# A change to a kernel

A Trainium2 kernel in Tile. Each change is traced through the code before it is run; then its result is given, and at the end why.

## The inputs

From the reference program:

~~~python
D_MODEL = 2048
BATCH = 1
SEQ = 256
DEPTH = 1
CHUNK = 64
Q_BLOCK = 128
ATT_HEADS = 4
ATT_HEAD_DIM = 128
ATT_V_DIM = 2 * ATT_HEAD_DIM
ATT_WIDTH = ATT_HEADS * ATT_V_DIM
ROPE_THETA = 10000.0
CONV_CH = D_MODEL - ATT_WIDTH
CONV_WIDTH = 31
QK_COLS = ATT_HEADS * 2 * ATT_HEAD_DIM
IN_COLS = 2 * QK_COLS + ATT_WIDTH + 2 * CONV_CH
MIX_WIDTH = ATT_WIDTH + CONV_CH
FFN_HIDDEN = int(math.ceil(8 * D_MODEL / 3 / 256) * 256)
EPS = 1e-6
LN_EPS = 1e-5
kernel_name = "hybrid_diffattn_conformerconv_block"
_drawn_inputs = setup_inputs
def setup_inputs(seed: int = 0) -> dict:
    key = jax.random.key(seed)
    ks = jax.random.split(key, 20)
    f32 = jnp.float32
    L = DEPTH
    d = ATT_HEAD_DIM
    nrm = lambda k, shape, s: jax.random.normal(k, shape, f32) * s
    return {
        "x": jax.random.normal(ks[0], (BATCH, SEQ, D_MODEL), f32),
        "norm1_g": 1.0 + nrm(ks[1], (L, D_MODEL), 0.02),
        "w_in": nrm(ks[2], (L, D_MODEL, IN_COLS), D_MODEL ** -0.5),
        "q_norm_g": 1.0 + nrm(ks[3], (L, d), 0.02),
        "k_norm_g": 1.0 + nrm(ks[4], (L, d), 0.02),
        "lambda_q1": nrm(ks[5], (L, d), 0.1),
        "lambda_k1": nrm(ks[6], (L, d), 0.1),
        "lambda_q2": nrm(ks[7], (L, d), 0.1),
        "lambda_k2": nrm(ks[8], (L, d), 0.1),
        "subln_g": 1.0 + nrm(ks[9], (L, ATT_V_DIM), 0.02),
        "conv_w": nrm(ks[10], (L, CONV_WIDTH, 1, CONV_CH), CONV_WIDTH ** -0.5),
        "conv_b": nrm(ks[11], (L, CONV_CH), 0.02),
        "conv_ln_g": 1.0 + nrm(ks[12], (L, CONV_CH), 0.02),
        "conv_ln_b": nrm(ks[13], (L, CONV_CH), 0.02),
        "w_out": nrm(ks[14], (L, MIX_WIDTH, D_MODEL), MIX_WIDTH ** -0.5),
        "norm2_g": 1.0 + nrm(ks[15], (L, D_MODEL), 0.02),
        "w_gate": nrm(ks[16], (L, D_MODEL, FFN_HIDDEN), D_MODEL ** -0.5),
        "w_up": nrm(ks[17], (L, D_MODEL, FFN_HIDDEN), D_MODEL ** -0.5),
        "w_down": nrm(ks[18], (L, FFN_HIDDEN, D_MODEL), FFN_HIDDEN ** -0.5),
    }
def setup_inputs(seed=0):
    import zlib
    import numpy as np
    out = dict(_drawn_inputs(seed))
    spreads = {}
    factors = {'norm1_g': 2.857,
     'q_norm_g': 5.88,
     'k_norm_g': 5.66,
     'lambda_k2': 3.823,
     'subln_g': 5.333,
     'conv_b': 3.369,
     'conv_ln_g': 6.362,
     'conv_ln_b': 7.004,
     'norm2_g': 4.373}
    for name, (base, spread) in spreads.items():
        noise = np.random.default_rng([zlib.crc32(name.encode()), seed]).standard_normal(out[name].shape)
        drawn = base * np.exp(spread * noise) if base else spread * noise
        out[name] = __import__('jax').numpy.asarray(drawn.astype(out[name].dtype))
    for name, factor in factors.items():
        out[name] = (out[name] * factor).astype(out[name].dtype)
    return out
~~~

## The kernel

This version passes the check below. Parts that the changes do not touch are left out, as marked.

~~~python
import math
from collections import deque
from contextlib import ExitStack
import numpy as np
import concourse.bass as bass
import concourse.tile as tile
from concourse import mybir
from concourse.masks import make_identity
from concourse._compat import with_exitstack
F32 = mybir.dt.float32
F32R = mybir.dt.float32r
AF = mybir.ActivationFunctionType
ALU = mybir.AluOpType
AX = mybir.AxisListType
P = 128
D = 2048
S = 256
NM = S // P
CHUNK = 64
H = 4
DH = 128
E = 2 * DH
CC = 1024
NCT = CC // P
W = 31
FF = 5632
KD = D // P
N = 512
LINE = 128
EDGE = 320
EPS = 1e-6
LN_EPS = 1e-5
LAMBDA_INIT = 0.8 - 0.6 * math.exp(0.0)
THETA = 10000.0
MASKED = -1.0e30
ROWS = (("norm1_g", "g1", KD), ("norm2_g", "g2", KD), ("subln_g", "sg", 2),
        ("conv_b", "cb", NCT), ("conv_ln_g", "lg", NCT), ("conv_ln_b", "lb", NCT))
VECS = ("q_norm_g", "k_norm_g", "lambda_q1", "lambda_k1", "lambda_q2", "lambda_k2")
NR = sum(n for _, _, n in ROWS)
AT = {key: sum(n for _, _, n in ROWS[:i]) for i, (_, key, _) in enumerate(ROWS)}
NK = 2
WARM = 17
NARROW = 2
WIDE = 4
XLOADS = {0: range(0, 1), 2: range(1, 2), 4: range(2, 4), 6: range(4, 8), 8: range(8, 12), 10: range(12, 16)}
XSQUARES = 4
XWHOLE = 40
OPENING = 2 * NARROW + WIDE - NARROW + (KD - WIDE) // NK
CONV_TILES = 2
AHEAD = 2
RAW_BUFS = 5
AUX = 4
LAG = (1, 3, 3)
COPY_LAG = 2
HL_BUFS = 3
KTILE_US = 1.335
TAP_US = 0.396
CHAIN_US = 0.127
LO_US = 0.568
FGROUPS = (4, 4, 3)
HK = KD // 2
NS = 4
REST = [k for k in range(KD) if k % HK >= NS]
TWOS = [tuple(REST[i : i + 2]) for i in range(0, len(REST), 2)]
BY_DMA = dict(g=TWOS[:2], u=TWOS[1::2])
ORDER = "sggsggsuusuu"
ORDERS = {0: "gugsgsgsusuu", 1: "gsggsgsuusuu"}
HD = N // P
NDS = (4, 4, 3)
PASS_PAIRS = ((4, 4), (4, 4), (2, 3))
DORDERS = {4: (ORDER, ORDER), 3: ("gguusggsuu", "gsgsgsuuu")}
HD_LAG = 3
DOWN_BY_DMA = {4: (dict(g=(0, 1), u=(1,)),) * 2, 3: (dict(g=(), u=()), dict(g=(0, 1), u=()))}
Q1, Q6, Q7, Q5, Q2, Q4, Q3, QX = range(8)
PRODUCTS = ((Q6, 5, 1), (Q7, 6, 2), (Q5, 4, 3), (Q4, 3, 0), (Q1, 0, 5), (Q2, 1, 6), (Q3, 2, 4))
SUMMED = 4
HI_AHEAD, LO_AHEAD = 3, 2
PAIR_BUFS = 2
SILU_LAG = 1
FIRSTS = [sum(FGROUPS[: g + 1]) for g in range(len(FGROUPS))]
def rope_constants():
    inv = np.float32(THETA) ** (-np.arange(0, DH, 2, dtype=np.float32) / np.float32(DH))
    ang = np.arange(S, dtype=np.float32)[:, None] * inv[None, :].astype(np.float32)
    c, s = np.cos(ang), np.sin(ang)
    return np.ascontiguousarray(
        np.stack([np.concatenate([c, c], -1), np.concatenate([-s, s], -1)], 1).astype(np.float32)
    )
def w_in_columns():
    q, k, v, a, g = (np.arange(1024) + 1024 * i for i in range(5))
    c = CONV_TILES * P
    conv = [part[i : i + c] for i in range(0, CC, c) for part in (g, a)]
    return np.concatenate([*conv, k[:N], q[:N], k[N:], q[N:], v])
@with_exitstack
def tile_block(
    ctx: ExitStack,
    tc: tile.TileContext,
    x, xt, w_in, conv_w, w_out, w_gate, w_up, w_down, gains, vecs, rope, out,
):
    nc = tc.nc
    PSUM = bass.MemoryType.PSUM
    act, dve, pool, pe, sp = nc.scalar, nc.vector, nc.gpsimd, nc.tensor, nc.sync
    const = ctx.enter_context(tc.tile_pool(name="const", bufs=1))
    lhs = ctx.enter_context(tc.tile_pool(name="lhs", bufs=KD // 2))
    wp = ctx.enter_context(tc.tile_pool(name="wp", bufs=4))
    early = ctx.enter_context(tc.tile_pool(name="early", bufs=2))
    prestack, keepstack = ExitStack(), ExitStack()
    ctx.enter_context(tc.tile_pool(name="edge", bufs=1, side="right")).tile([P, EDGE // 4], F32, tag="edge", name="edge")
    keep = keepstack.enter_context(tc.tile_pool(name="keep", bufs=1, side="right"))
    small = keepstack.enter_context(tc.tile_pool(name="small", bufs=4, side="right"))
    pre = prestack.enter_context(tc.tile_pool(name="pre", bufs=2))
    acc_ps = ctx.enter_context(tc.tile_pool(name="acc", bufs=4, space=PSUM))
    aux_ps = ctx.enter_context(tc.tile_pool(name="aux", bufs=AUX, space=PSUM))
    h = [keep.tile([P, D], F32, tag=f"h{m}", name=f"h{m}") for m in range(NM)]
    away = ctx.enter_context(tc.tile_pool(name="away", bufs=1, space=bass.MemoryType.DRAM))
    hd = [away.tile([P, D], F32, tag=f"hd{m}", name=f"hd{m}") for m in range(NM)]
    ident = const.tile([P, P], F32, tag="ident", name="ident")
    make_identity(nc, ident)
    neghalf = const.tile([P, 8], F32, tag="neghalf", name="neghalf")
    pool.memset(neghalf, -0.5)
    def warm_up(n):
        warm = aux_ps.tile([P, N], F32, tag="aux", name="ps_warm")
        for _ in range(n):
            pe.transpose(warm[:, :P], ident, ident)
    warm_up(WARM)
    cols = const.tile([P, NR], F32, tag="cols", name="cols")
    act.dma_start(out=cols, in_=gains)
    act.copy(small.tile([P, 8], F32, tag="rsq", name="first"), neghalf)
    def col(key, k):
        return cols[:, AT[key] + k : AT[key] + k + 1]
    cw = pre.tile([P, LINE * 2], F32, tag="cw", name="cw", bufs=1)[:, : NCT * W].rearrange("p (c w) -> p c w", c=NCT)
    gcs = {}
    neg_lam = const.tile([P, 1], F32, tag="neg_lam", name="neg_lam")
    rt = pre.tile([P, NM, 2, DH], F32, tag="vb", name="rt")
    gb = pre.tile([P, 2, DH], F32, tag="att", name="gb", bufs=4)
    lamv = pre.tile([P, 4, DH], F32, tag="vc", name="lamv")
    def late_loads():
        sp.dma_start(out=cw.rearrange("p c w -> p (c w)"), in_=conv_w)
        for t, v in ((gb, vecs[:2]), (lamv, vecs[2:])):
            sp.dma_start(out=t, in_=v.rearrange("(o v) d -> o v d", o=1).to_broadcast(list(t.shape)))
        for m in range(NM):
            sp.dma_start(out=rt[:, m], in_=rope[m * P : (m + 1) * P])
    def late_constants():
# ... lines 143 to 147 left out
        for i, key in enumerate("qk"):
            for m in range(NM):
                t = pre.tile([P, 2, DH], F32, tag=f"gcs{key}{m}", name=f"gcs{key}{m}", bufs=1)
# ... lines 151 to 154 left out
        lp = pre.tile([P, 2, DH], F32, tag="att", name="lp", bufs=4)
# ... lines 156 to 159 left out
    ls = const.tile([P, 2], F32, tag="ls", name="ls")
    def negative_lambda():
        le = const.tile([P, 2], F32, tag="le", name="le")
        act.activation(le, ls, AF.Exp)
        pool.tensor_tensor(neg_lam, le[:, 1:2], le[:, 0:1], ALU.subtract)
        pool.tensor_scalar(neg_lam, neg_lam, 1.0, -LAMBDA_INIT, ALU.mult, ALU.add)
    def rsqrt_mean(dst, ss, n, eps):
        k = dst.shape[-1]
        t = small.tile([P, 8], F32, tag="rsq", name="rsq")
        pool.tensor_scalar(t[:, :k], ss, 1.0 / n, eps, ALU.mult, ALU.add)
        pool.tensor_tensor(dst, t[:, :k], neghalf[:, :k], ALU.pow)
    halves = {}
    def lhs_pair(pfx, k):
        if k % 2 == 0:
            halves[pfx] = lhs_two(pfx, k)
        return tuple(t[:, k % 2, :] for t in halves[pfx])
    def lhs_two(pfx, k):
        return tuple(lhs.tile([P, 2, S], F32R, tag=f"l{x}", name=f"{pfx}{x}{k}") for x in ("hi", "lo"))
    def split_scaled(pair, src, scale):
        hi, lo = pair
        act.activation(hi, src, AF.Copy, scale=scale)
        dve.scalar_tensor_tensor(lo, src, scale, hi.bitcast(F32), ALU.mult, ALU.subtract)
    running = []
    def start(gen):
        running.append(gen)
    def resume():
        chunks_done[0] += 1
        for g in list(running):
            if next(g, StopIteration) is StopIteration:
                running.remove(g)
    def lag(n):
        for _ in range(n):
            yield
    held = [0]
    def room(n, hold=0):
        while held[0] + n > AUX:
            yield
        held[0] += hold
    side = []
    credit = [0.0]
    turn = [0]
    def spend(us):
        credit[0] -= us
    def run_side():
        credit[0] = min(credit[0] + KTILE_US, KTILE_US)
        while side and credit[0] > 0:
            side_step()
    def side_step():
        two = side[:2]
        turn[0] += 1
        q = two[turn[0] % len(two)]
        spend(TAP_US if len(two) > 1 else TAP_US + CHAIN_US)
        q.popleft()()
        if not q:
            side.remove(q)
    chunks = []
    before = {}
    def block(w, cols, ks, xs, done=None, bkey=None, first=True, last=True, spare=False, cuts=()):
        ks = list(ks)
        cols = [(cols, N)] if isinstance(cols, int) else cols
# ... lines 220 to 231 left out
    def load_chunk(c):
        view = lambda t: t.rearrange("p (k n) -> p k n", n=c["width"])[:, : c["nk"]]
        c["view"] = view
        if c.get("spare_raw"):
            c["raw"] = view(early.tile([P, 4 * N], F32, tag="wb", name="raw")[:, : NK * N])
        else:
            c["raw"] = view(wp.tile([P, NK * N], F32, tag="raw", name="raw", bufs=RAW_BUFS))
        o = 0
        rows = c["w"].rearrange("(k p) n -> p k n", p=P)
        for col, n in c["cols"]:
            sp.dma_start(out=c["raw"][:, :, o : o + n], in_=rows[:, c["rows"], col : col + n])
            o += n
    def round_chunk(c):
        c["hi"] = c["view"](wp.tile([P, NK * N], F32R, tag="whi", name="whi", bufs=HL_BUFS))
        act.copy(c["hi"], c["raw"])
        if c["by_dma"]:
            c["lo"] = c["view"](wp.tile([P, NK * N], F32R, tag="wlo", name="wlo", bufs=HL_BUFS))
            act.activation(c["lo"], c["raw"], AF.Copy, scale=-1.0)
            pool.dma_start(out=c["lo"], in_=c["raw"].bitcast(F32R), accum_op=ALU.add)
    def split_chunk(c):
        if not c["by_dma"]:
            c["lo"] = c["view"](wp.tile([P, NK * N], F32R, tag="wlo", name="wlo", bufs=HL_BUFS))
            dve.tensor_tensor(c["lo"], c["raw"], c["hi"].bitcast(F32), ALU.subtract)
            spend(LO_US * c["nk"] * c["width"] / N)
    def operand(xs, k):
        while (pair := xs(k)) is None:
            while side:
                side_step()
            resume()
        return pair
    accs = {}
    def multiply(c):
        hi, lo = c["hi"], c["lo"]
        key = c["bkey"]
        if c["first"]:
            if c["spare"]:
                while held[0] + NM > AUX:
                    resume()
                held[0] += NM
                accs[key] = [aux_ps.tile([P, N], F32, tag="aux", name="acc") for _ in range(NM)]
            else:
                accs[key] = [acc_ps.tile([P, N], F32, tag="acc", name="acc") for _ in range(NM)]
# ... lines 274 to 276 left out
        def first_half(m, j):
            ms = slice(m * P, (m + 1) * P)
            xhi, xlo = operand(c["xs"], c["k0"] + j)
            pe.matmul(ps[m], xhi[:, ms], hi[:, j, :], start=c["first"] and j == 0, stop=False)
            pe.matmul(ps[m], xlo[:, ms], hi[:, j, :], start=False, stop=False)
        def second_half(m, j):
            ms = slice(m * P, (m + 1) * P)
            xhi, _ = operand(c["xs"], c["k0"] + j)
            pe.matmul(ps[m], xhi[:, ms], lo[:, j, :], start=False, stop=c["last"] and j == nk - 1)
        if c is chunks[-1]:
            for m in range(NM):
                for half in (first_half, second_half):
                    for j in range(nk):
                        half(m, j)
        else:
            for j in range(nk):
                for m in range(NM):
                    first_half(m, j)
            resume()
            run_side()
            for m in range(NM):
                for j in range(nk):
                    second_half(m, j)
        resume()
        run_side()
        if c["done"]:
            start(c["done"](ps))
    def multiply_wide(c):
# ... lines 305 to 307 left out
        for ps, ms, cs in outs:
            pe.matmul(ps, xhi[:, ms], c["hi"][:, 0, cs], start=False, stop=False)
            pe.matmul(ps, xlo[:, ms], c["hi"][:, 0, cs], start=False, stop=False)
        resume()
        run_side()
        for ps, ms, cs in outs:
            pe.matmul(ps, xhi[:, ms], c["lo"][:, 0, cs], start=False, stop=False)
        resume()
        run_side()
    def run_chunks():
        n = len(chunks)
        i = j = 0
        pairs = [k for k in range(n) if chunks[k].get("kind") == "s"]
        raws = [k for k in range(n) if chunks[k].get("kind") != "s" and not chunks[k].get("spare_raw")]
        loaded, split = set(), set()
        def load(k):
            if k not in loaded:
                loaded.add(k)
                if k in before:
                    before[k]()
                chunks[k]["load" if chunks[k].get("kind") != "s" else "fetch"](chunks[k])
        def split_next():
            chunks[j]["split"](chunks[j])
            split.add(j)
        ahead = [[k for k in which if k >= pairs[2]] for which in (raws, pairs)]
        place = [{k: a for a, k in enumerate(which)} for which in (raws, pairs)]
        def freed(side, t):
            which, bufs = ((raws, RAW_BUFS), (pairs, PAIR_BUFS))[side]
            if not ahead[side] or pairs[2] - 1 not in loaded:
                return None
            k = which[place[side][ahead[side][0]] - bufs]
            return k if k in split and (t >= k or not chunks[k]["by_dma"]) else None
        def load_freed(t):
            while True:
                ready = [(k, side) for side in range(2) if (k := freed(side, t)) is not None]
                if not ready:
                    return
                load(ahead[min(ready)[1]].pop(0))
        for t in range(n):
            hi_lead, lo_lead = lead(t)
            while j < min(i, t + 1 + lo_lead):
                split_next()
                j += 1
            load_freed(t)
            while i < min(n, t + 1 + hi_lead):
                load(i)
                for which in ahead:
                    if i in which:
                        which.remove(i)
                chunks[i]["round"](chunks[i])
                i += 1
                if hi_lead == lo_lead:
                    split_next()
                    j += 1
            while j < min(n, t + 1 + lo_lead):
                split_next()
                j += 1
            load_freed(t)
            chunks[t]["multiply"](chunks[t])
            if chunks[t].get("prompt") and chunks[t]["done"]:
                resume()
        while running:
            resume()
    xT = {}
    rstd1s = const.tile([P, NM], F32, tag="rstd1", name="rstd1")
    rstd1 = [rstd1s[:, m : m + 1] for m in range(NM)]
    eps1s = const.tile([P, NM], F32, tag="eps1", name="eps1")
    eps1 = [eps1s[:, m : m + 1] for m in range(NM)]
    def square_sum(src, accum, **kw):
        junk = keep.tile([P, N], F32, tag="junk", name="junk")
        act.activation(junk[:, : src.shape[-1]], src, AF.Square, accum_out=accum, **kw)
    qkT = {key: pre.tile([P, 2 * H, S], F32, tag=f"{key}T", name=f"{key}T", bufs=1) for key in "qk"}
    def x_load(ks):
        half = qkT["qk"[ks[0] // 8]]
        sp.dma_start(out=half[:, ks[0] % 8 : ks[-1] % 8 + 1, :], in_=xt[:, ks[0] : ks[-1] + 1, :])
    def x_split(ks):
        for k in ks:
            xT[k] = lhs_pair("x", k)
            split_scaled(xT[k], qkT["qk"[k // 8]][:, k % 8, :], col("g1", k))
    def x_square(n):
        part = lambda i: qkT["qk"[i // 2]][:, i % 2 * XSQUARES : (i % 2 + 1) * XSQUARES, :]
        act.activation(part(n), part(n), AF.Square)
        if n:
            dve.tensor_tensor(part(0), part(0), part(n), ALU.add)
    def x_norm():
        for n in range(KD // XSQUARES):
            while len(xT) < (n + 1) * XSQUARES:
                yield
            x_square(n)
# ... lines 397 to 402 left out
        ps = aux_ps.tile([P, N], F32, tag="aux", name="ps_n")
        for m in range(NM):
            pe.matmul(ps[:, m : m + 1], sq[:, 0, m * P : (m + 1) * P], neghalf[:, :1], start=True, stop=True)
        yield
        ss = small.tile([P, NM], F32, tag="ss1", name="ss1")
        act.copy(ss, ps[:, :NM])
        act.activation(small.tile([P, 8], F32, tag="first", name="first"), neghalf, AF.Sigmoid)
        rsqrt_mean(rstd1s, ss, -D / 2, EPS)
        pool.tensor_scalar(eps1s, ss, -2.0 * EPS / D, EPS * EPS, ALU.mult, ALU.add)
        yield
        normed.append(True)
    normed = []
    chunks_done = [0]
    NB = N // P
    HN = N // 2
    UP = NB * (S + W - 1)
    upad = [pre.tile([P, -(-UP // LINE) * LINE], F32, tag=f"upad{b}", name=f"upad{b}", bufs=1)[:, :UP].rearrange(
# ... lines 420 to 422 left out
    y = pre.tile([P, NCT, S], F32, tag="y", name="y", bufs=1)
    def glu_done(c0, nct, ps):
        w = nct * P
        while not normed:
            yield
        yield
        sig = []
        for m in range(NM):
            sig.append(pre.tile([P, HN], F32, tag="p1", name="sig"))
# ... lines 432 to 434 left out
        for m in range(NM):
            u = pre.tile([P, HN], F32, tag="wt", name="u", bufs=4)
# ... lines 437 to 443 left out
        pt = aux_ps.tile([P, 2, S], F32, tag="aux", name="ps_u")
# ... lines 445 to 454 left out
    def tap(k, ct):
        src = upad[ct // NB][:, ct % NB, k : k + S]
        wk = cw[:, ct, k : k + 1]
        dve.scalar_tensor_tensor(y[:, ct, :], src, wk, y[:, ct, :], ALU.mult, ALU.add)
        if k == W - 1:
            tapped[ct // NB] += 1
            if tapped[ct // NB] == NB:
                start(conv_back(ct // NB))
    tapped = [0, 0]
    ytok = {}
    stats = [small.tile([P, 2, dve.BN_STATS_DIM], F32, tag=f"stats{m}", name=f"stats{m}", bufs=1) for m in range(NM)]
    mixc = {}
    mixa = {}
    def conv_back(b):
# ... lines 469 to 471 left out
        for m in range(NM):
            pt = aux_ps.tile([P, N], F32, tag="aux", name="ps_y")
# ... lines 474 to 489 left out
        act.activation(small.tile([P, 8], F32, tag="rsq", name="first"), neghalf, AF.Silu)
        mv = small.tile([P, NM, 2], F32, tag="mv", name="mv")
        for m in range(NM):
            dve.bn_aggr(mv[:, m, :], stats[m].rearrange("p a b -> p (a b)"))
        lnr = small.tile([P, NM], F32, tag="lnr", name="lnr")
        rsqrt_mean(lnr, mv[:, :, 1], 1.0, LN_EPS)
        lnb = small.tile([P, NM], F32, tag="lnb", name="lnb")
# ... lines 497 to 504 left out
        for b in range(2):
            for t in range(NB // 2):
                yield from room(1)
                pt = aux_ps.tile([P, 2, S], F32, tag="aux", name="ps_ln")
# ... lines 509 to 512 left out
                for j in range(2):
                    ct = b * NB + 2 * t + j
                    z = pre.tile([P, S], F32, tag="p1", name="z")
                    act.activation(z, pt[:, j, :], AF.Silu, bias=col("lb", ct), scale=col("lg", ct))
                    hi = keep.tile([P, S], F32R, tag="mchi", name=f"mchi{ct}", bufs=NCT)
                    lo = keep.tile([P, S], F32R, tag="mclo", name=f"mclo{ct}", bufs=NCT)
# ... lines 519 to 523 left out
    v_sb = [pre.tile([P, H * E], F32, tag=f"v{m}", name=f"v{m}", bufs=1) for m in range(NM)]
# ... lines 525 to 538 left out
    def qk_rows(key, b, m, ps):
        G = N // DH
        spend(1.65)
        ss = small.tile([P, G], F32, tag="ssq", name="ssq")
        for j in range(G):
            square_sum(ps[:, j * DH : (j + 1) * DH], ss[:, j : j + 1], scale=DH ** -0.5)
        f = small.tile([P, G], F32, tag="f" + key, name="f" + key, bufs=4)
# ... lines 546 to 550 left out
        t1 = pre.tile([P, G, DH], F32, tag="vb", name="t1")
        t2 = pre.tile([P, G, DH], F32, tag="vc", name="t2")
        tab = gcs[key, m]
        hd = DH // 2
        raw = ps.rearrange("p (g d) -> p g d", g=G)
# ... lines 556 to 566 left out
        pt = aux_ps.tile([P, G, P], F32, tag="aux", name="ps_qk")
# ... lines 568 to 575 left out
    eps_s = small.tile([P, H, NM], F32, tag="eps_s", name="eps_s", bufs=1)
    def attend_scores(hd):
# ... lines 578 to 580 left out
        for m in range(NM):
            L = (m + 1) * P
            sc = aux_ps.tile([P, 2, S], F32, tag="aux", name="ps_s")
# ... lines 584 to 590 left out
        for m in range(NM):
            L = (m + 1) * P
            sc = scs[m]
            dve.memset(sc[:CHUNK, :, L - CHUNK : L], MASKED)
            nmx = small.tile([P, 2], F32, tag="nmx", name="nmx")
# ... lines 596 to 602 left out
        for m in range(NM):
            L = (m + 1) * P
            pr = pre.tile([P, 2, S], F32, tag="pr", name="pr", bufs=4)
            sm = small.tile([P, 2], F32, tag="sm", name="sm")
# ... lines 607 to 614 left out
        for m in range(NM):
            L = (m + 1) * P
            r = small.tile([P, 1], F32, tag="r", name="r")
            c = small.tile([P, 1], F32, tag="a1", name="c")
            dve.reciprocal(r, sms[m][:, 1:2])
            dve.scalar_tensor_tensor(c, sms[m][:, 0:1], neg_lam, r, ALU.mult, ALU.mult)
            wt = pre.tile([P, S], F32, tag="wt", name="wt", bufs=4)
# ... lines 622 to 628 left out
        pt = aux_ps.tile([P, 3, P], F32, tag="aux", name="ps_wt")
# ... lines 630 to 635 left out
    def v_done(b, ps):
        yield
        for m in range(NM):
            act.activation(v_sb[m][:, b * N : (b + 1) * N], ps[m], AF.Copy, scale=rstd1[m])
        yield
        for hd in (2 * b, 2 * b + 1):
            start(attend_values(hd))
            yield
    def attend_values(hd):
        while hd not in wTs:
# ... lines 646 to 649 left out
        o = aux_ps.tile([P, NM, E], F32, tag="aux", name="ps_o")
# ... lines 651 to 655 left out
        ss = small.tile([P, NM], F32, tag="sso", name="sso")
        for m in range(NM):
            square_sum(o[:, m, :], ss[:, m : m + 1], scale=E ** -0.5)
        r = small.tile([P, NM], F32, tag="ro", name="ro")
# ... lines 660 to 662 left out
        for m in range(NM):
            at_ = pre.tile([P, E], F32, tag="att", name="att", bufs=4)
# ... lines 665 to 669 left out
        pt = aux_ps.tile([P, 2, S], F32, tag="aux", name="ps_at")
# ... lines 671 to 673 left out
        for e in range(2):
            mixa[2 * hd + e] = lhs_pair("a", 2 * hd + e) if hd >= 2 else tuple(
                keep.tile([P, S], F32R, tag=t, name=t, bufs=4) for t in ("mahi", "malo"))
            act.activation(mixa[2 * hd + e][0], pt[:, e, :], AF.Copy, scale=col("sg", e))
        for e in range(2):
            hi, lo = mixa[2 * hd + e]
            dve.scalar_tensor_tensor(lo, pt[:, e, :], col("sg", e), hi.bitcast(F32), ALU.mult, ALU.subtract)
        spend(-0.9)
    ss2 = [const.tile([P, 4], F32, tag=f"ss2_{m}", name=f"ss2_{m}") for m in range(NM)]
    rstd2s = const.tile([P, NM], F32, tag="rstd2", name="rstd2")
    rstd2 = [rstd2s[:, m : m + 1] for m in range(NM)]
    def h_squares(n, cs):
        for m in range(NM):
            square_sum(h[m][:, cs], ss2[m][:, n : n + 1])
            pool.dma_start(out=hd[m][:, cs], in_=h[m][:, cs])
    def out_done(n, ps):
        if not n:
            prestack.close()
            ffn["pool"] = fp = ctx.enter_context(tc.tile_pool(name="ffn", bufs=1))
            ffn["rows"] = fp.tile([P, 2, NS, S], F32, tag="wh", name="hn", bufs=2)
            for t in ("chi", "clo"):
                ffn[t] = fp.tile([P, len(REST), S], F32R, tag=t, name=t)
# ... lines 696 to 700 left out
        if n == D // N - 1:
            h_squares(n, cs)
            yield
            ss = small.tile([P, NM], F32, tag="ssh", name="ssh")
# ... lines 705 to 709 left out
        for t in range(0, N // P, 2):
            k = n * (N // P) + t
            yield from room(1)
            pt = aux_ps.tile([P, 2, S], F32, tag="aux", name="ps_h")
# ... lines 714 to 716 left out
            if k % HK < NS:
                rows = ffn["rows"][:, k // HK, k % HK : k % HK + 2, :]
                for i in range(2):
                    act.activation(rows[:, i, :], pt[:, i, :], AF.Copy, scale=col("g2", k + i))
            else:
                a = REST.index(k)
                hi, lo = (ffn[x][:, a : a + 2, :] for x in ("chi", "clo"))
                for i in range(2):
                    act.activation(hi[:, i, :], pt[:, i, :], AF.Copy, scale=col("g2", k + i))
                for i in range(2):
                    dve.scalar_tensor_tensor(lo[:, i, :], pt[:, i, :], col("g2", k + i), hi[:, i, :].bitcast(F32),
                                             ALU.mult, ALU.subtract)
                    plain[k + i] = (hi[:, i, :], lo[:, i, :])
            yield
        if n < D // N - 1:
            h_squares(n, cs)
        if n == HK * P // N:
            yield
            start(make_forms())
        if n == D // N - 1:
            yield
            yield
            keepstack.close()
            ffn["late"] = ctx.enter_context(tc.tile_pool(name="late", bufs=1, side="right"))
    ffn = {}
    plain = {}
    actT = {}
    def transposed(j, aa):
        last = j + 1 in FIRSTS and NDS[group_of(j)[0]] < HD
        b = j - group_of(j)[1]
        for t in range(N // P // 2):
            pool_, tag = (acc_ps, "acc") if last else (aux_ps, "aux")
            pt = pool_.tile([P, 2, S], F32, tag=tag, name="ps_a")
# ... lines 750 to 755 left out
            if b < 2 and 2 * t < nd:
                if not b and not t:
                    raw_act[g] = ffn["late"].tile([P, 2, nd, S], F32, tag="draw", name="raw_act")
                end = min(2 * t + 2, nd)
                act.copy(raw_act[g][:, b, 2 * t : end, :], pt[:, : end - 2 * t])
                if 2 * t + 2 <= PASS_PAIRS[g][0]:
                    yield from lag(3 if last else 6)
                if b and end == nd:
                    start(make_down_forms(g))
                if 2 * t + 2 <= PASS_PAIRS[g][0]:
                    continue
            hi, lo = lhs_two("a", j * (N // P) + 2 * t)
            act.copy(hi, pt)
            yield from lag(1 if last else 2)
            dve.tensor_tensor(lo, pt, hi.bitcast(F32), ALU.subtract)
            for i in range(2):
                actT[j * (N // P) + 2 * t + i] = (hi[:, i, :], lo[:, i, :])
            yield from lag(1 if last else 3 if closing(j) else 4)
    def closing(j):
        return j + 1 in FIRSTS and NDS[group_of(j)[0]] == HD
    def group_of(j):
        j0 = 0
        for g, nb in enumerate(FGROUPS):
            if j < j0 + nb:
                return g, j0
            j0 += nb
    raw_act = {}
    down_forms = {}
    def make_down_forms(g):
        nd = NDS[g]
        gap = lambda: lag(5 if FGROUPS[g] == 4 else 2)
        raw = raw_act.pop(g)
        a11, a21 = (raw[:, 0, :, m * P : (m + 1) * P] for m in range(NM))
        a12, a22 = (raw[:, 1, :, m * P : (m + 1) * P] for m in range(NM))
        one = lambda tag, dt, name: lhs.tile([P, 4, P], dt, tag=tag, name=name)[:, :nd]
        hi = [one("lhi", F32R, "dhi") for _ in range(4)]
        lo = [one("llo", F32R, "dlo") for _ in range(4)]
        f4, f5, f6, f2 = (one(t, F32, "dsums") for t in ("lhi", "lhi", "llo", "llo"))
        act.copy(hi[0], a11)
        dve.scalar_tensor_tensor(f4, a21, -1.0, a22, ALU.mult, ALU.subtract)
        yield from gap()
        act.copy(hi[1], a12)
        dve.scalar_tensor_tensor(f5, f4, -1.0, a11, ALU.mult, ALU.subtract)
        yield from gap()
        act.activation(hi[2], a22, AF.Copy, scale=-1.0)
        dve.tensor_tensor(f6, a11, a21, ALU.subtract)
        yield from gap()
        hs = ffn["late"].tile([P, 2, nd, P], F32R, tag="dhs", name="dhs")
        for i, f in ((0, f4), (1, f5)):
            act.copy(hs[:, i], f)
        dve.tensor_tensor(f2, a12, f5, ALU.subtract)
        yield from gap()
        act.copy(hi[3], f2)
        for i, a in ((0, a11), (1, a12)):
            dve.tensor_tensor(lo[i], a, hi[i].bitcast(F32), ALU.subtract)
            yield from gap()
        dve.scalar_tensor_tensor(lo[2], a22, -1.0, hi[2].bitcast(F32), ALU.mult, ALU.subtract)
        yield from gap()
        dve.tensor_tensor(lo[3], f2, hi[3].bitcast(F32), ALU.subtract)
        yield from gap()
        ls = ffn["late"].tile([P, 4, nd, P], F32R, tag="draw", name="dls")
        act.copy(ls[:, 3], f6)
        for i, (f, h) in enumerate(((f4, hs[:, 0]), (f5, hs[:, 1]), (f6, ls[:, 3]))):
            dve.tensor_tensor(ls[:, i], f, h.bitcast(F32), ALU.subtract)
            if i:
                yield from gap()
        down_forms[g] = {f: (hi[i], lo[i]) for i, f in enumerate((0, 1, 3, 2))}
        down_forms[g].update({4: (hs[:, 0], ls[:, 0]), 5: (hs[:, 1], ls[:, 1]), 6: (ls[:, 3], ls[:, 2])})
    forms = {}
    def make_forms():
        fp = ffn["pool"]
        rows = ffn["rows"]
        a11, a21 = (rows[:, 0, :, m * P : (m + 1) * P] for m in range(NM))
        a12, a22 = (rows[:, 1, :, m * P : (m + 1) * P] for m in range(NM))
        fhi = fp.tile([P, 7, NS, P], F32R, tag="fhi", name="fhi")
        flo = fp.tile([P, 7, NS, P], F32R, tag="flo", name="flo")
        f = fp.tile([P, 7, NS, P], F32, tag="wh", name="sums", bufs=2)
        dve.scalar_tensor_tensor(f[:, 4], a21, -1.0, a22, ALU.mult, ALU.subtract)
        dve.scalar_tensor_tensor(f[:, 5], f[:, 4], -1.0, a11, ALU.mult, ALU.subtract)
        act.copy(fhi[:, 0], a11)
        act.copy(fhi[:, 1], a12)
        act.activation(fhi[:, 3], a22, AF.Copy, scale=-1.0)
        yield
        dve.tensor_tensor(f[:, 6], a11, a21, ALU.subtract)
        dve.tensor_tensor(f[:, 2], a12, f[:, 5], ALU.subtract)
        yield
        act.copy(fhi[:, 4:7], f[:, 4:7])
        act.copy(fhi[:, 2], f[:, 2])
        for i, a in ((0, a11), (1, a12)):
            dve.tensor_tensor(flo[:, i], a, fhi[:, i].bitcast(F32), ALU.subtract)
        yield
        dve.scalar_tensor_tensor(flo[:, 3], a22, -1.0, fhi[:, 3].bitcast(F32), ALU.mult, ALU.subtract)
        dve.tensor_tensor(flo[:, 2], f[:, 2], fhi[:, 2].bitcast(F32), ALU.subtract)
        yield
        dve.tensor_tensor(flo[:, 4:7], f[:, 4:7], fhi[:, 4:7].bitcast(F32), ALU.subtract)
        forms.update(pair={f: (fhi[:, f], flo[:, f]) for f in range(7)})
    def load_pair(c):
        c["b"] = early.tile([P, 4, N], F32, tag="wb", name="wb")
        for i, kind in enumerate("ug"):
            w, col = c["from"][kind]
            sp.dma_start(out=c["b"][:, 2 * i : 2 * i + 2, :],
                         in_=w.rearrange("(k p) n -> p k n", p=P)[:, c["rows"], col : col + N])
    def round_pair(c):
        fp = ffn["pool"]
        while "pair" not in forms or "late" not in ffn:
            resume()
        b = c["b"]
        c["rounded"] = True
        c["hi"] = fp.tile([P, 7, N], F32R, tag="wh", name="wh", bufs=2)
        act.copy(c["hi"][:, SUMMED:], b[:, 1:])
        if "t" not in c:
            first_sums(c, dve)
    def first_sums(c, engine):
        b = c["b"]
        c["t"] = t = ffn["pool"].tile([P, 4, N], F32, tag="wt", name="wt")
        engine.tensor_tensor(t[:, 2:4], b[:, 1:3], b[:, 0:1].to_broadcast([P, 2, N]), ALU.subtract)
    def last_sums(c, engine):
        b, t = c["b"], c["t"]
        yield engine.tensor_tensor(t[:, 1], b[:, 1], t[:, 3], ALU.add)
        yield engine.tensor_tensor(t[:, 0], t[:, 1], b[:, 3], ALU.subtract)
    def sums_aside():
        pairs = [c for c in chunks if c.get("kind") == "s"]
        n = next((n for n, c in enumerate(pairs) if not c.get("rounded")), None)
        if n and "b" in pairs[n] and "lo" in pairs[n - 1]:
            c = pairs[n]
            first_sums(c, pool)
            c["summed"] = len(list(last_sums(c, pool)))
    def split_pair(c):
        hi, b, t = c["hi"], c["b"], c["t"]
        lob = ffn["late"].tile([P, 7 - SUMMED, N], F32R, tag="wlb", name="wlb", bufs=2)
        lot = ffn["late"].tile([P, SUMMED, N], F32R, tag="wlt", name="wlt", bufs=2)
        sums = iter(()) if c.get("summed") else last_sums(c, dve)
        def rest(lo, raw, h):
            dve.tensor_tensor(lo, raw, h.bitcast(F32), ALU.subtract)
        act.copy(hi[:, 2:SUMMED], t[:, 2:])
        rest(lob[:, :1], b[:, 1:2], hi[:, SUMMED : SUMMED + 1])
        next(sums, None)
        rest(lob[:, 1:], b[:, 2:], hi[:, SUMMED + 1 :])
        next(sums, None)
        act.copy(hi[:, :2], t[:, :2])
        rest(lot[:, 2:], t[:, 2:], hi[:, 2:SUMMED])
        rest(lot[:, :2], t[:, :2], hi[:, :2])
        c["lo"] = [lot[:, i] for i in range(SUMMED)] + [lob[:, i] for i in range(7 - SUMMED)]
    def sum_bank(c, i):
        sums = c["sums"]
        if i not in sums:
            tag, pool_ = ("acc", acc_ps) if (i < 4) != c["swap"] else ("aux", aux_ps)
            sums[i] = pool_.tile([P, N], F32, tag=tag, name=f"q{i}")
        return sums[i]
    def multiply_pair(c):
        while (fs := c["pairs"]()) is None or len(plain) < len(REST):
            resume()
        for n, (q, f, w) in enumerate(PRODUCTS):
            hi, lo = (x[:, c["p"], :] for x in fs[f])
            ps = sum_bank(c, q)
            first, last = c["first"].get(q), c["last"].get(q)
            pe.matmul(ps, hi, c["hi"][:, w], start=bool(first), stop=False)
            pe.matmul(ps, lo, c["hi"][:, w], start=False, stop=False)
            pe.matmul(ps, hi, c["lo"][w], start=False, stop=bool(last))
            if n in (1, 3, 5):
                resume()
        resume()
        if c["done"]:
            start(c["done"](c["sums"]))
    def multiply_two(c):
        hi, lo = c["hi"], c["lo"]
        qs = (Q3, QX) if c["kind"] == "u" else (Q2, Q4)
        xs = []
        for k in c["ks"]:
            while (x := c["plain"](k)) is None:
                resume()
            xs.append(x)
        def first_half(m):
            ms = slice(m * P, (m + 1) * P)
            ps = sum_bank(c, qs[m])
            pe.matmul(ps, xs[i][0][:, ms], hi[:, i, :], start=i == 0 and bool(c["first"].get(qs[m])), stop=False)
            pe.matmul(ps, xs[i][1][:, ms], hi[:, i, :], start=False, stop=False)
        def second_half(m):
            ms = slice(m * P, (m + 1) * P)
            for i in range(2):
                pe.matmul(sum_bank(c, qs[m]), xs[i][0][:, ms], lo[:, i, :], start=False,
                          stop=i == 1 and bool(c["last"].get(qs[m])))
        if c is chunks[-1]:
            for i in range(2):
# ... lines 940 to 942 left out
            for a in range(0, N, N // 2):
                cs = slice(a, a + N // 2)
                ps = acc_ps.tile([P, N], F32, tag="acc", name=f"qe{a}")[:, : N // 2]
# ... lines 946 to 949 left out
                for i in range(2):
                    pe.matmul(ps, xs[i][0][:, P:], lo[:, i, cs], start=False, stop=i == 1)
                c["sums"]["ends"].append(ps)
        else:
            for i in range(2):
                for m in range(NM):
                    first_half(m)
            resume()
            for m in range(NM):
                second_half(m)
        resume()
        if c["done"]:
            start(c["done"](c["sums"]))
    def fast_block(order, pairs, twos, sources, operands, half, whole, by_dma=dict(g=(), u=()), swap=False):
        units, sums = [], {}
        left = dict(s=list(pairs), g=list(twos), u=list(twos))
        for kind in order:
            what = left[kind].pop(0)
            c = dict(kind=kind, sums=sums, swap=swap, done=None, first={}, last={}, rows=what["rows"], **operands)
            if kind == "s":
                c.update(p=what["p"], fetch=load_pair, by_dma=False, round=round_pair, split=split_pair, multiply=multiply_pair,
                         uses=[q for q, _, _ in PRODUCTS])
                c["from"] = sources
            else:
                w, col = sources[kind]
                c.update(ks=what["ks"], w=w, nk=2, width=N, cols=[(col, N)], by_dma=what["k"] in by_dma[kind],
                         load=load_chunk, round=round_chunk, split=split_chunk, multiply=multiply_two,
                         uses=(Q3, QX) if kind == "u" else (Q2, Q4))
            units.append(c)
        assert not any(left.values())
        for q in range(8):
            users = [c for c in units if q in c["uses"]]
            users[0]["first"][q] = users[-1]["last"][q] = True
        [c for c in units if c["kind"] != "u"][-1]["done"] = half
        units[-1].update(done=whole, prompt=True)
        chunks.extend(units)
    def gate_up_block(j):
        fast_block(ORDERS.get(j, ORDER), [dict(p=p, rows=slice(p, p + HK + 1, HK)) for p in range(NS)],
                   [dict(ks=ks, rows=slice(ks[0], ks[1] + 1, ks[1] - ks[0]), k=ks) for ks in TWOS],
                   dict(g=(w_gate, j * N), u=(w_up, j * N)),
                   dict(pairs=lambda: forms.get("pair"), plain=plain.get),
                   products_done, lambda sums: block_done(j, sums),
                   BY_DMA if j > 1 and j not in FIRSTS else dict(g=(), u=BY_DMA["u"] if j else ()), swap=not j)
    def down_pass(g, j0, nb):
        k0 = j0 * HD
        for i, order in enumerate(DORDERS[nb]):
            nd = PASS_PAIRS[g][i]
            ks = [k for k in range(nb * HD) if k >= 2 * HD or k % HD >= nd]
            twos = [dict(ks=(k0 + a, k0 + b), rows=slice(k0 + a, k0 + b + 1, b - a), k=i)
                    for i, (a, b) in enumerate(zip(ks[::2], ks[1::2]))]
            n = 2 * i
            end = {}
            fast_block(order, [dict(p=p, rows=slice(k0 + p, k0 + p + HD + 1, HD)) for p in range(nd)], twos,
                       dict(g=(w_down, n * N), u=(w_down, (n + 1) * N)),
                       dict(pairs=lambda: down_forms.get(g), plain=actT.get),
                       lambda sums, n=n, end=end: down_half(g, n, sums, end),
                       lambda sums, n=n, end=end: down_whole(g, n, sums, end), DOWN_BY_DMA[nb][i])
    halfway = {}
    def bank_sums(q):
        w1, u2, u3, w4 = (ffn["late"].tile([P, N], F32, tag=f"sum{i}", name=f"sum{i}") for i in range(4))
        act.copy(w1, q[Q1])
        yield
        dve.tensor_tensor(u2, q[Q6], w1, ALU.add)
        dve.tensor_tensor(w1, q[Q2], w1, ALU.add)
        dve.tensor_tensor(u3, q[Q7], u2, ALU.add)
        dve.tensor_tensor(u2, q[Q5], u2, ALU.add)
        dve.tensor_tensor(w4, q[Q5], u3, ALU.add)
        dve.tensor_tensor(u3, q[Q4], u3, ALU.add)
        sums_aside()
        return (w1, u3), (u2, w4)
    def products_done(q):
        g, u = yield from bank_sums(q)
        halfway.update(u=u)
        yield from lag(SILU_LAG)
        for m, t in enumerate(g):
            act.activation(t, t, AF.Silu, scale=rstd2[m])
            act.activation(t, t, AF.Copy, scale=rstd2[m])
        halfway.update(g=g)
    def block_done(j, q):
        while "u" not in halfway:
            yield
        u = halfway.pop("u")
        for m, i in enumerate((Q3, QX)):
            dve.tensor_tensor(u[m], q[i], u[m], ALU.add)
        while "g" not in halfway:
            yield
        g = halfway.pop("g")
        for m in range(NM):
            dve.tensor_tensor(u[m], u[m], g[m], ALU.mult)
        yield from lag(6 if closing(j) else 4)
        yield from transposed(j, u)
    hend = []
    def at_end(g, n):
        return g == len(FGROUPS) - 1 and n + 2 == D // N
    def fetch_end():
        t = ffn["pool"].tile([P, 7, NS, P], F32, tag="fhi", name="hend")
        t = t.rearrange("p a b c -> p (a b c)")
        for m in range(NM):
            hend.append(t[:, m * 2 * N : (m + 1) * 2 * N])
        for a in range(0, 2 * N, N):
            for m in range(NM):
                sp.dma_start(out=hend[m][:, a : a + N], in_=hd[m][:, D - 2 * N + a : D - N + a])
    def down_half(g, n, q, end):
        gs, us = yield from bank_sums(q)
        if not at_end(g, n):
            end.update(us=us)
            yield from lag(HD_LAG)
        for m in range(NM):
            cs = slice(n * N, (n + 1) * N)
            if not at_end(g, n):
                pool.dma_start(out=hd[m][:, cs], in_=gs[m], accum_op=ALU.add)
            else:
# ... lines 1062 to 1068 left out
    def down_whole(g, n, q, end):
        while "us" not in end:
            yield
        us = end["us"]
        for m, i in enumerate((Q3, QX)):
            if not at_end(g, n):
                dve.tensor_tensor(us[m], q[i], us[m], ALU.add)
                continue
            w = N // 2
            for a in range(0, N, w):
                hs = hend[m][:, N + a : N + a + w]
                dve.tensor_tensor(hs, hs, q["ends"][a // w] if m else q[i][:, a : a + w], ALU.add)
                (act if m and a else sp).dma_start(
                    out=out[m * P : (m + 1) * P, (n + 1) * N + a : (n + 1) * N + a + w], in_=hs)
        if not at_end(g, n):
# ... lines 1084 to 1110 left out
    for ks, first, last in ((range(0, 4), True, False), (range(4, 8), False, False), (range(8, 16), False, True)):
# ... lines 1112 to 1123 left out
    def last_row_but_one(q):
        yield
        dve.tensor_tensor(hend[1][:, N:], hend[1][:, N:], q[QX], ALU.add)
# ... lines 1127 to 1132 left out
    def opening(i):
        def begin():
            if i in XLOADS:
                x_load(XLOADS[i])
            x_split([k for k in chunks[i]["ks"] if k not in xT])
            if not i:
                start(x_norm())
            if i == OPENING - 1:
                start(late_constants())
        return begin
    def x_whole():
        for m in range(NM):
            for a in range(0, D, D // 2):
                sp.dma_start(out=h[m][:, a : a + D // 2], in_=x[m * P : (m + 1) * P, a : a + D // 2])
    for i in range(OPENING):
        before[i] = opening(i)
    before[XWHOLE] = x_whole
    run_chunks()
_FLAT = {"x": (S, D), "xt": None, "w_in": (D, 5120), "conv_w": (W, CC), "w_out": (D, D), "w_gate": (D, FF),
         "w_up": (D, FF), "w_down": (FF, D)}
def kernel(**inputs):
# ... lines 1154 to 1164 left out
    for name, a in given.items():
        a = np.ascontiguousarray(a)
        arrays[f"in_{name}_dram"] = a
        args.append(nc.dram_tensor(f"in_{name}_dram", a.shape, mybir.dt.from_np(a.dtype), kind="ExternalInput").ap())
    args.append(nc.dram_tensor("out_0_dram", (S, D), F32, kind="ExternalOutput").ap())
# ... lines 1170 to 1174 left out
~~~

## The check

Each version is built for the chip and then run in the instruction-level simulator with its race detector on. The run must end, and the outputs must be finite and agree with the reference within bounds. A version can fail by a data race, a semaphore race, a deadlock, NaN or inf, wrong values, a read of memory that it has not written, or a refusal by the build. The simulator fills memory that was never written with NaN and refuses most reads of bytes that still belong to an earlier tile. Tile gives a tile its slot at its first write; tiles of one tag take their slots in the order in which the code first writes them, while other ready work may be reordered; a deadlock over slots is found when the kernel is built.

## Change 1, to the kernel above

~~~diff
--- before.py
+++ after.py
@@ -64,7 +64,7 @@
 TWOS = [tuple(REST[i : i + 2]) for i in range(0, len(REST), 2)]
 BY_DMA = dict(g=TWOS[:2], u=TWOS[1::2])
 ORDER = "sggsggsuusuu"
-ORDERS = {0: "gugsgsgsusuu", 1: "gsggsgsuusuu"}
+ORDERS = {0: "gugusgsgssuu", 1: "gsggsgsuusuu"}
 HD = N // P
 NDS = (4, 4, 3)
 PASS_PAIRS = ((4, 4), (4, 4), (2, 3))
@@ -76,6 +76,7 @@
 SUMMED = 4
 HI_AHEAD, LO_AHEAD = 3, 2
 PAIR_BUFS = 2
+PAIRS_AHEAD = 5
 SILU_LAG = 1
 FIRSTS = [sum(FGROUPS[: g + 1]) for g in range(len(FGROUPS))]
 def rope_constants():
@@ -319,7 +320,8 @@
         i = j = 0
         pairs = [k for k in range(n) if chunks[k].get("kind") == "s"]
         raws = [k for k in range(n) if chunks[k].get("kind") != "s" and not chunks[k].get("spare_raw")]
-        loaded, split = set(), set()
+        loaded, split, unfinished = set(), set(), []
+        first = min(k for k in range(n) if "kind" in chunks[k])
         def load(k):
             if k not in loaded:
                 loaded.add(k)
@@ -329,6 +331,8 @@
         def split_next():
             chunks[j]["split"](chunks[j])
             split.add(j)
+            if chunks[j].get("kind") == "s":
+                unfinished.append(chunks[j])
         ahead = [[k for k in which if k >= pairs[2]] for which in (raws, pairs)]
         place = [{k: a for a, k in enumerate(which)} for which in (raws, pairs)]
         def freed(side, t):
@@ -362,7 +366,12 @@
             while j < min(n, t + 1 + lo_lead):
                 split_next()
                 j += 1
+            while unfinished:
+                finish_pair(unfinished.pop(0))
             load_freed(t)
+            if t == first - PAIRS_AHEAD:
+                for k in pairs[:PAIR_BUFS]:
+                    load(k)
             chunks[t]["multiply"](chunks[t])
             if chunks[t].get("prompt") and chunks[t]["done"]:
                 resume()
@@ -734,10 +743,8 @@
             yield
             start(make_forms())
         if n == D // N - 1:
-            yield
-            yield
             keepstack.close()
-            ffn["late"] = ctx.enter_context(tc.tile_pool(name="late", bufs=1, side="right"))
+            ffn["late"] = ctx.enter_context(tc.tile_pool(name="late", bufs=1, side="right", reuse_waits="tile"))
     ffn = {}
     plain = {}
     actT = {}
@@ -857,7 +864,7 @@
                          in_=w.rearrange("(k p) n -> p k n", p=P)[:, c["rows"], col : col + N])
     def round_pair(c):
         fp = ffn["pool"]
-        while "pair" not in forms or "late" not in ffn:
+        while "pair" not in forms:
             resume()
         b = c["b"]
         c["rounded"] = True
@@ -876,26 +883,32 @@
     def sums_aside():
         pairs = [c for c in chunks if c.get("kind") == "s"]
         n = next((n for n, c in enumerate(pairs) if not c.get("rounded")), None)
-        if n and "b" in pairs[n] and "lo" in pairs[n - 1]:
+        if n and "b" in pairs[n] and "finished" in pairs[n - 1]:
             c = pairs[n]
             first_sums(c, pool)
             c["summed"] = len(list(last_sums(c, pool)))
     def split_pair(c):
+        while "late" not in ffn:
+            resume()
         hi, b, t = c["hi"], c["b"], c["t"]
         lob = ffn["late"].tile([P, 7 - SUMMED, N], F32R, tag="wlb", name="wlb", bufs=2)
         lot = ffn["late"].tile([P, SUMMED, N], F32R, tag="wlt", name="wlt", bufs=2)
         sums = iter(()) if c.get("summed") else last_sums(c, dve)
-        def rest(lo, raw, h):
-            dve.tensor_tensor(lo, raw, h.bitcast(F32), ALU.subtract)
         act.copy(hi[:, 2:SUMMED], t[:, 2:])
         rest(lob[:, :1], b[:, 1:2], hi[:, SUMMED : SUMMED + 1])
         next(sums, None)
         rest(lob[:, 1:], b[:, 2:], hi[:, SUMMED + 1 :])
         next(sums, None)
-        act.copy(hi[:, :2], t[:, :2])
         rest(lot[:, 2:], t[:, 2:], hi[:, 2:SUMMED])
-        rest(lot[:, :2], t[:, :2], hi[:, :2])
+        c["lot"] = lot
         c["lo"] = [lot[:, i] for i in range(SUMMED)] + [lob[:, i] for i in range(7 - SUMMED)]
+    def finish_pair(c):
+        hi, t = c["hi"][:, :2], c["t"][:, :2]
+        act.copy(hi, t)
+        rest(c["lot"][:, :2], t, hi)
+        c["finished"] = True
+    def rest(lo, raw, h):
+        dve.tensor_tensor(lo, raw, h.bitcast(F32), ALU.subtract)
     def sum_bank(c, i):
         sums = c["sums"]
         if i not in sums:
@@ -989,7 +1002,8 @@
                    dict(g=(w_gate, j * N), u=(w_up, j * N)),
                    dict(pairs=lambda: forms.get("pair"), plain=plain.get),
                    products_done, lambda sums: block_done(j, sums),
-                   BY_DMA if j > 1 and j not in FIRSTS else dict(g=(), u=BY_DMA["u"] if j else ()), swap=not j)
+                   BY_DMA if j > 1 and j not in FIRSTS else dict(g=(), u=BY_DMA["u"]) if j else
+                   dict(g=TWOS[2:], u=TWOS[2:3]), swap=not j)
     def down_pass(g, j0, nb):
         k0 = j0 * HD
         for i, order in enumerate(DORDERS[nb]):
@@ -1010,10 +1024,10 @@
         act.copy(w1, q[Q1])
         yield
         dve.tensor_tensor(u2, q[Q6], w1, ALU.add)
+        dve.tensor_tensor(u3, q[Q7], u2, ALU.add)
         dve.tensor_tensor(w1, q[Q2], w1, ALU.add)
-        dve.tensor_tensor(u3, q[Q7], u2, ALU.add)
+        dve.tensor_tensor(w4, q[Q5], u3, ALU.add)
         dve.tensor_tensor(u2, q[Q5], u2, ALU.add)
-        dve.tensor_tensor(w4, q[Q5], u3, ALU.add)
         dve.tensor_tensor(u3, q[Q4], u3, ALU.add)
         sums_aside()
         return (w1, u3), (u2, w4)
~~~

### Trace

1. The diff, hunk by hunk.
 - `ORDERS[0]` becomes "gugusgsgssuu".
 - `PAIRS_AHEAD = 5` is new.
 - `run_chunks` gains `unfinished` and `first`; `split_next` queues pairs; `finish_pair` runs after the rounds; `pairs[:PAIR_BUFS]` are loaded at `t == first - PAIRS_AHEAD` (tag "wb").
 - `out_done` drops two yields before `keepstack.close()`; pool "late" gets `reuse_waits="tile"`.
 - `round_pair` no longer waits for "late"; `split_pair` does.
 - `sums_aside` tests "finished" instead of "lo".
 - `split_pair` gives columns 0:2 of `hi` and `lot` to `finish_pair`; `rest` moves out.
 - Block 0 gets its own `by_dma`.
 - `bank_sums` reorders four of its adds.

2. Order string. `REST` is 4..7 and 12..15, so there are four `TWOS`. "gugusgsgssuu" has g at 0,2,5,7, u at 1,3,10,11 and s at 4,6,8,9: four each. `assert not any(left.values())` holds. The half callback goes to chunk +9 and the whole one to +11.

3. PSUM in block 0. With `swap` true, indices 4..7 (Q2, Q4, Q3, QX) come from acc and 0..3 from aux. Chunk +0 takes Q2, Q4; +1 takes Q3, QX; +4 takes the four aux banks in `PRODUCTS` order. The acc order equals the old one, and aux is now needed one chunk later. `first` and `last` are computed from the new order: the first user of Q2 is still a g chunk over all 128 partitions and 512 columns, with `start` on its i==0 matmul. Each bank holds one group, so no start flag clears another group's bits. Closed.

4. Which pairs share slots? `lead` is left out; with HI_AHEAD 3 and LO_AHEAD 2, trip t does split(t+2), round(t+3), finish(t+2), multiply(t). First pair: round(+4) at t=+1, split and finish at +2, multiply at +4. Middle: round(+6) at +3, split and finish at +4. Last: round(+9) at +6, split and finish at +7. For any lead, finishes drain before the trip's multiply, so `lot[:, :2]` and `hi[:, :2]` are written before `c["lo"][w]` or `c["hi"][:, w]` is read for w=0,1.

5. Adjacent pairs +8 and +9: tag "wt" in the ffn pool has one slot. At t=+6 the program has split(+8), then round(+9) with `first_sums` writing a new `t`, then finish(+8) reading the old `t`. Does this lock? The new tile takes its slot only at its first write, after the old tile's release, so that DVE instruction is not ready. Finish(+8) needs only `t` and `hi` of +8, both already written, and may be ordered ahead as other ready work. It writes no new tile. No wait leads from finish(+8) back to `first_sums` of +9, so there is no cycle.

6. Tag "wh", two slots. round(+9) needs the slot of +6, whose multiply comes later in trip +6. If ACT stands at that copy, multiply(+6) must proceed without it: it reads hi and lo of +6, finished in trip +4. Finish(+8)'s ACT copy may sit behind it and still follows. round(+8) at +5 needs +4, multiplied at +4. "wlt"/"wlb", two slots: split(+9) at +7 needs +6, multiplied. The next block's pairs sit at 13, 16, 18, 21, spaced wider. No cycle.

7. "wb" slots. Pairs +4 and +6 take both slots at first-5. Would a later `spare_raw` chunk stand behind them? Its "wb" tile would be third, and its round precedes the pairs' rounds on ACT: a deadlock. Which chunks carry `spare_raw` lies in left-out lines, so only that part stays open. Pair +8 loads at the end of t=+4, once `pairs[2] - 1` = +7 is loaded and +4 is split; `finish_pair` never reads `b`, so split really is the last use. Pair +9 needs split(+6), done in trip +4. `load` skips loaded chunks, so the main loop does not fetch twice.

8. By-DMA in block 0. The conditional gives j=0 `dict(g=TWOS[2:], u=TWOS[2:3])`, and j=1 what it had. By-DMA chunks are +5, +7 and +10. `round_chunk` writes `lo` = -raw rounded, then the Pool-queue DMA accumulates raw; accumulation belongs to that queue per the Trainium skill's DMA page. `split_chunk` skips them. In `freed`, the `t >= k` test delays reuse of such a raw slot. Three "wlo" slots are taken in code order: +3 in split at t=+1, +5 in round at +2, +7 in round at +4. Closed.

9. `keepstack.close()` two resumes earlier. Who still uses keep or small? `h_squares(3)` and `ss` come before the transposing loop; n<3 generators run their `h_squares` at their end and were started a w_out block earlier. Lines 705-709 are unseen, but precede the close in the same generator. Removed yields carry no semaphores; in-flight reads of `h` by the Pool-queue DMA into `hd` are tile accesses that Tile tracks. The late tiles lie on those bytes, and `reuse_waits="tile"` reads as waiting per overlapping old tile. Its spelling and soundness remain for the check.

10. Does anything use `ffn["late"]` too early? `round_pair` writes only ffn-pool tiles. `split_pair` loops on `"late" not in ffn`; at t=+2 the last w_out chunk's generator is already in `running`, so resumes reach the close provided `room(1)` is granted. `bank_sums` starts after +9, later still.

11. `sums_aside`: n is the first unrounded pair, and it needs pair n-1 "finished", so the Pool-engine write of the new `t` follows all reads of the old one in code. The operands are SBUF, legal for GpSimd.

12. `bank_sums`: u2=Q6+Q1, u3=Q7+u2, w1=Q2+Q1, w4=Q5+u3, u2=Q5+u2, u3=Q4+u3. Each old value is read before its overwrite; results equal the old ones. One PSUM operand per add.

13. `rest` does `h.bitcast(F32)` on a slice, as before; `t[:, 0]` and `t[:, 1]` are written by the two `next(sums, None)` calls or by Pool before finish reads them.

14. Weighing: no printed line yields a fault. The riskiest new access is the `t` of +9 against finish(+8); it closes because finish allocates nothing and depends on nothing of +9. What remains is a late `spare_raw` chunk behind the early pair loads, and the new pool argument. The forecast is a pass, with deadlock as the main alternative.

Verdict before the run: it passes the check (chance of passing: 72 in 100).

### Result

The version deadlocked.

~~~text
DeadlockException: Deadlock detected!
Tile wt_3538 (needed by I-3539, InstTensorTensor from kernel.py::878) is waiting for a slot of tag 'wt' (without tag= or offset=, a tile's tag is its name) of pool 'ffn' (bufs=1); all of that tag's slots are held by wt_3511.
Tile wb_3573 (needed by I-3574, InstDMACopy from kernel.py::863) is waiting for a slot of tag 'wb' (without tag= or offset=, a tile's tag is its name) of pool 'early' (bufs=2); all of that tag's slots are held by wb_3479, wb_3533.
If the tiles on a line above must be live at the same time, raise bufs= for their tag or give some of them another tag.
  line 1184, in kernel: with tile.TileContext(nc) as tc, tc.manual_schedule():
~~~

## Trying a fix

The message says that wt_3538, needed by I-3539 at line 878 in `first_sums`, waits for the one "wt" slot, held by wt_3511. The build is under `tc.manual_schedule()`, so, contrary to step 5, DVE keeps code order. In "gugusgsgssuu" pairs +8 and +9 are adjacent. Trip +6 splits +8, rounds +9, then runs `finish_pair` for +8. Its `rest` reads wt_3511 but stands behind I-3539 on DVE: a cycle. wb_3573 (line 863), likely pair 16, only follows: it needs pair +9's "wb" tile, read by I-3539. The deferral with the late drain set it off. The old tile's readers must precede the next pair's first sums. Draining before a pair's round supplies this, without a second "wt" slot; no other printed order has adjacent pairs.

~~~diff
--- before.py
+++ after.py
@@ -359,4 +359,6 @@
                     if i in which:
                         which.remove(i)
+                while unfinished and chunks[i].get("kind") == "s":
+                    finish_pair(unfinished.pop(0))
                 chunks[i]["round"](chunks[i])
                 i += 1
~~~

In trip +6 both reads of the old "wt" tile now stand before `first_sums` of +9. The "wh" slot for +9 waits for multiply(+6), whose operands were finished in trip +4, so ACT closes no cycle there. No tile or space is added. The early "wb" loads and `reuse_waits="tile"` may still hide a later fault, since the build stopped here, but a pass is likelier. Chance of passing: 84 in 100.

The patched version passed the check.

The run confirms the cycle on the one "wt" slot, and the patch cures the fault for the check; it was not run on a chip. The leads rest on left-out lines, so trip +6, and which pairs the numbers belong to, are inferred. The order itself is not: the added loop acts only where a pair is still unfinished when another pair is about to be rounded. The try's sentence that the old tile's readers must precede the next pair's first sums is too strict: only the DVE `rest` stood behind the blocked DVE write. The copy in `finish_pair` is on ACT, where that write does not block it. Given up is the deferral of pair +8's finish past the round of +9; the new order string and the other hunks stay. No printed order shows another place to mend.

## Why change 1 failed

The deciding rule comes from the code, the first message and the passing run. Under `tc.manual_schedule()` the code's order on an engine was kept, so with one slot every read of the old tile on the engine that first writes the new tile must stand before that write. Tile may reorder other ready work, but nothing here let the blocked write be overtaken.

Two parts of change 1 were needed together: `finish_pair` runs only after the trip's round loop, and "gugusgsgssuu" sets two pairs side by side. Before the change `split_pair` itself held the two deferred reads, `act.copy(hi[:, :2], t[:, :2])` and `rest(lot[:, :2], ...)`, so a split ended them before a later round, and "gugsgsgsusuu" had no adjacent pairs.

On a chip. The build stops while the instructions are being ordered, so no program exists and nothing reaches a chip.

The trace in hindsight. Step 5 went wrong. It wrote down the exact order, split(+8), round(+9), finish(+8), on one "wt" slot, then let it go with "may be ordered ahead as other ready work". That treated a reordering as certain, and no printed line made it happen. The kernel's hand-placed `lag`, `spend` and `run_side` calls already suggested that its order was meant literally. "Finish(+8) needs only `t` and `hi`" was beside the point once it stood behind a blocked DVE instruction.

Step 4 checked `finish_pair` only against the PE reads, and step 14 repeated step 5's closure. Step 6's account of the "wh" slot holds: the copy of +9 waits only for multiply(+6), on another engine.

Step 7's open worry, a `spare_raw` load behind the early pair loads, and step 9's `reuse_waits="tile"` are not what failed: both stand in the patched version.

To carry over. When a change moves a tile's last reads later, place them in code order against the first write of the tile that needs its slot, at the closest spacing the order string allows. Under `tc.manual_schedule()` a cycle closes if such a read, or anything it waits for, stands behind that write on its engine. Do not close a blocked write ahead of the releasing read on the hope of reordering.
